# A change to a kernel

A Trainium2 kernel in raw Bass. Each change is traced through the code before it is run; then its result is given, and at the end why.

## The inputs

From the reference program:

~~~python
D_MODEL = 1024
BATCH = 1
SEQ = 256
DEPTH = 2
HEAD_DIM = 64
ROPE_THETA = 500000.0
ROPE_FRAC = 4
EPS = 1e-6
Q_BLOCK = 128
A_WIDTH = D_MODEL // 2
A_GROUPS = 4
A_GDIM = A_WIDTH // A_GROUPS
A_CHUNK = 128
B_HEADS = 8
B_QK_DIM = 32
B_V_DIM = 2 * B_QK_DIM
B_WIDTH = B_HEADS * B_V_DIM
C_WIDTH = D_MODEL // 2
C_KERNEL = 31
D_HEADS = 8
D_KV_GROUPS = 2
D_WIDTH = D_HEADS * HEAD_DIM
CMP_BLOCK = 32
CMP_STRIDE = 16
CMP_HIDDEN = 2 * HEAD_DIM
SLC_BLOCK = 64
SLC_TOPK = 16
WINDOW = 512
MEM_TOKENS = 256
M_HEADS = 4
M_WIDTH = M_HEADS * HEAD_DIM
MIX_WIDTH = A_WIDTH + B_WIDTH + M_WIDTH
EVEN_SPLITS = (A_WIDTH, A_WIDTH, A_WIDTH,
               2 * B_HEADS * B_QK_DIM, 2 * B_HEADS * B_QK_DIM, B_WIDTH, B_WIDTH,
               M_WIDTH, M_WIDTH)
ODD_SPLITS = (C_WIDTH, C_WIDTH, C_WIDTH,
              D_WIDTH, 6 * D_KV_GROUPS * HEAD_DIM, 3 * D_HEADS, D_WIDTH,
              M_WIDTH, M_WIDTH)
EVEN_IN = sum(EVEN_SPLITS)
ODD_IN = sum(ODD_SPLITS)
DEPTH_2 = 1
def setup_inputs(seed=0):
    out = dict(first_inputs(seed))
    for name, value in second_inputs(seed + 1).items():
        if name != "x":
            out[name + "_2"] = value
    return out
def setup_inputs(seed=0):
    import zlib
    import numpy as np
    out = dict(_drawn_inputs(seed))
    spreads = {}
    factors = {'mem_norm': 8.0,
     'l0_a_vnorm': 5.371,
     'l0_b_qnorm': 3.176,
     'l0_b_knorm': 3.023,
     'l0_b_lk1': 3.407,
     'l0_b_lq2': 200.0,
     'l0_b_subln': 3.843,
     'l0_m_qnorm': 8.0,
     'l0_m_knorm': 8.0,
     'l1_c_conv_b': 4.896,
     'l1_c_norm': 3.642,
     'l1_d_qnorm': 8.0,
     'l1_d_knorm': 8.0,
     'l1_d_cmp_pos_k': 21.539,
     'l1_d_cmp_pos_v': 31.072,
     'l1_m_qnorm': 8.0,
     'l1_m_knorm': 8.0,
     'norm1_w_2': 4.024,
     'merge_gate_b_2': 8.0,
     'ret_gn_w_2': 21.809,
     'lru_conv_b_2': 20.762,
     'lru_b_r_2': 49.715,
     'lru_b_i_2': 41.483,
     'norm2_w_2': 13.13,
     'ffn_conv_b_2': 19.313,
     'norm_f_w_2': 22.813}
    for name, (base, spread) in spreads.items():
        noise = np.random.default_rng([zlib.crc32(name.encode()), seed]).standard_normal(out[name].shape)
        drawn = base * np.exp(spread * noise) if base else spread * noise
        out[name] = __import__('jax').numpy.asarray(drawn.astype(out[name].dtype))
    for name, factor in factors.items():
        out[name] = (out[name] * factor).astype(out[name].dtype)
    return out
~~~

## The kernel

This version passes the check below. Parts that the changes do not touch are left out, as marked.

~~~python
from contextlib import ExitStack
import numpy as np
import concourse.bass as bass
from concourse import mybir
F32 = mybir.dt.float32
F32R = mybir.dt.float32r
I32 = mybir.dt.int32
ALU = mybir.AluOpType
ACT = mybir.ActivationFunctionType
AX_X = mybir.AxisListType.X
P = 128
S = 256
T = S // P
D = 1024
KT = D // P
CH = 512
HC = CH // 2
HALF = KT * HC
QUARTER = HALF // 2
LO_COLS = 256
# ... lines 21 to 23 left out
LEAD = 2
# ... lines 25 to 34 left out
FFN_STEPS = 6
EARLY = [("ident", P), ("causal", 3 * P), ("tril_t", P), ("cos0", 2 * 4), ("sin0", 2 * 4),
         ("mem_norm", KT), ("l0_norm", KT), ("a_vnorm", 512), ("a_bs", 4), ("a_ws_t", 512),
         ("b_qnorm", 32), ("b_knorm", 32), ("b_lq1", 32), ("b_lk1", 32), ("b_lq2", 32), ("b_lk2", 32),
         ("b_subln", 64), ("m0_qnorm", 64), ("m0_knorm", 64), ("m1_qnorm", 64), ("m1_knorm", 64),
         ("l1_norm", KT), ("cos1", 2 * 8), ("sin1", 2 * 8), ("cos_cmp", 8), ("sin_cmp", 8),
         ("cmp_mask", 2 * 16), ("cmp_valid", 2), ("conv_w", 4 * 31), ("conv_b", 4), ("c_norm", 512),
         ("d_qnorm", 64), ("d_knorm", 64), ("cmp_pos", 32), ("cmp_w2", 128), ("inv_freq", 64)]
LATE = [("norm1", KT), ("decay", RET_HEADS * 3 * P), ("ret_gn", KT), ("merge_b", 2 * KT), ("lru_conv_w", KT * 4),
        ("lru_conv_b", KT), ("lru_b_r", KT), ("lru_b_i", KT), ("lru_lambda", KT), ("norm2", KT),
        ("ffn_conv_w", 24 * 3), ("ffn_conv_b", 24), ("norm_f", D)]
def offsets(spec):
    out, at = {}, 0
    for name, width in spec:
        out[name] = (at, width)
        at += width
# ... lines 51 to 68 stand in the diff
        self.index = {n: i for i, n in enumerate(names)}
        self.after = {}
        assert len(self.index) == len(names)
    def slot(self, name):
        return self.index[name] % len(self.full)
    def claim(self, eng, name):
        turn = self.index[name] // len(self.full)
        if turn > 0:
            eng.wait_ge(self.free[self.slot(name)], turn)
    def arrived(self, eng, name):
        eng.wait_ge(self.full[self.slot(name)], self.index[name] // len(self.full) + 1)
    def read(self, eng, name):
        eng.wait_ge(self.free[self.slot(name)], self.index[name] // len(self.full) + 1)
    def filled(self, ins, name):
        ins.then_inc(self.full[self.slot(name)], 1)
    def freed(self, ins, name, eng):
        ins.then_inc(self.free[self.slot(name)], 1)
        self.read(eng, name)
class Milestones:
    def __init__(self, sem, names):
        self.sem, self.names, self.done = sem, names, 0
    def mark(self, ins, name, eng):
        assert self.names[self.done] == name, (self.names[self.done], name)
        self.done += 1
        ins.then_inc(self.sem, 1)
        eng.wait_ge(self.sem, self.done)
    def wait(self, eng, name):
        eng.wait_ge(self.sem, self.names.index(name) + 1)
class Chain:
    def __init__(self, eng, sem):
        self.eng, self.sem, self.count = eng, sem, 0
    def __call__(self, ins):
        self.count += 1
        ins.then_inc(self.sem, 1)
        self.eng.wait_ge(self.sem, self.count)
class Unit:
# ... lines 105 to 117 left out
    def cols(self, t, kb):
        at = self.keys[0] * t + P * kb
# ... lines 120 to 127 left out
    before = fill_after(i - 1, n) // KT if i else 0
    return range(before, fill_after(i, n) // KT)
def xpose_names():
# ... lines 131 to 137 left out
    out += [f"x2_{j}" for j in range(4)] + ["rq0", "rq1", "rk0", "rk1"] + [("ret", h) for h in range(RET_HEADS)]
    out += [f"ret_y{j}" for j in range(4)] + [f"x3_{j}" for j in range(4)]
    return out
def proj_names():
    out = []
    for b in ["kv0", "b_q", "b_k", "m_qg0", "b_v"] + L0_FILL + ["out0"] + \
# ... lines 144 to 151 stand in the diff
    return out
def build(nc, early_d, late_d, positions_d, x_d, mem_d, blocks_d, out_d):
    e_at, e_width = offsets(EARLY)
# ... lines 155 to 161 stand in the diff
        def sem(name):
            return ctx.enter_context(nc.semaphore(name))
        x = sb("x", [P, T, D])
        h_rows = sb("h_rows", [P, T, D])
        rows = sb("rows", [P, T, 4096])
        with ExitStack() as first_layers:
            h_whole, y_whole = ([first_layers.enter_context(nc.sbuf_tensor(n, [P, KT, S], F32))]
                                for n in ("h_whole", "y_whole"))
            mem_t = [first_layers.enter_context(nc.sbuf_tensor("mem_t", [P, KT, S], F32))]
            w_whole = first_layers.enter_context(nc.sbuf_tensor("w_whole", [P, WHOLE_SLOTS, HALF], F32))
# ... lines 172 to 177 stand in the diff
        attention = sb("attention", [P, 3584])
        mkv = attention[:, 0:2048].rearrange("p (l t n) -> p l t n", l=2, t=T)
        mk_t = attention[:, 2048:3072].rearrange("p (l a s) -> p l a s", l=2, a=2)
# ... lines 181 to 185 left out
        half_bias = sb("half_bias", [P, 4 * KT])
        decay_coef = sb("decay_coef", [P, 2, KT])
        lam_exp_in = sb("lam_exp_in", [P, KT])
# ... lines 189 to 217 left out
        psum = ctx.enter_context(nc.psum_tensor("psum", [P, 8, 512], F32))
        PROJ_BANK, SCORE_BANK, XPOSE_BANK = 0, 2, 5
        def E(name, rows_=P):
            at, width = e_at[name]
            return early[0:rows_, at:at + width]
        def L(name):
            at, width = l_at[name]
            return late[:, at:at + width]
        def out_tile(i):
# ... lines 227 to 247 stand in the diff
                     xpose_names())
        n_units = len(UNITS0) + len(UNITS1)
        score = Ring([sem(f"score_full{i}") for i in range(3)], [sem(f"score_free{i}") for i in range(3)],
# ... lines 251 to 255 left out
        normed = Milestones(sem("normed"), ["mem", "x0", "mk0", "q", "k", "mq0", "a_v", "y_m0", "y_a0", "y_b",
# ... lines 257 to 261 left out
        mean_ready = Milestones(sem("mean_ready"), [n for n, _ in NORMS])
        rstd_ready = Milestones(sem("rstd_ready"), [n for n, _ in NORMS])
        squares = Milestones(sem("squares"), ["mem", "x0", "x1", "x2", "x3", "final"])
        lam_dots = sem("lam_dots")
        lam_exp = sem("lam_exp")
        gate_m = Milestones(sem("gate_m"), [0, 1])
        fill_act = Milestones(sem("fill_act"), [(0, k, p) for p in range(8) for k in (("square", "tanh") if p < 4 else ("tanh",))] +
                              [(1, "tanh", p) for p in range(4, 8)])
        fill_poly = Milestones(sem("fill_poly"), [(0, p) for p in range(4)])
        ws_ready = sem("ws_ready")
        rest_done = sem("rest_done")
        x_ready = Milestones(sem("x_ready"), ["x1", "x2", "x3", "final"])
        gates_tanh = sem("gates_tanh")
        hid_tanh = Milestones(sem("hid_tanh"), ["k", "v"])
# ... lines 276 to 290 left out
        stored = sem("stored")
        def wait_half(eng, half):
# ... lines 293 to 298 stand in the diff
            return w[q // 2 % SPLIT_SLOTS][:, q % 2 * QUARTER:(q % 2 + 1) * QUARTER]
# ... lines 300 to 305 stand in the diff
        def slot_left(eng, part):
            if part > 0:
                last = max(j for j in whole_done if j % WHOLE_SLOTS == part - 1)
                eng.wait_ge(*whole_done[last])
            else:
                eng.wait_ge(*whole_done[whole_index[("kv1", 1)]])
        def out_ring(c):
            return (proj, PROJ_BANK) if c < 2 else (score, SCORE_BANK)
        def turned(eng, *names):
            for name in names:
                xpose.read(eng, name)
        def chunk_read(eng, name):
            for half in range(2):
                proj.read(eng, (name, half))
# ... lines 320 to 323 left out
        def conv_tap(f, tap):
            return E("conv_w")[:, 31 * f + tap:31 * f + tap + 1], conv_in[f][:, tap:tap + S], conv_out[:, f, :]
# ... lines 326 to 336 stand in the diff
                wait_half(pe, half)
# ... lines 338 to 343 stand in the diff
                return begun[0] if begun[0] else -LEAD
            def fill(ring, mm, name):
                ring.filled(mm, name)
                ring.after[name] = level()
# ... lines 348 to 355 left out
            def pick(pair, *at):
                return [part[at] for part in pair]
            def rows_piece(name, half, src, cols=HC):
                proj.claim(pe, (name, half))
                begin((name, half))
                w = half_view((name, half))
# ... lines 362 to 368 stand in the diff
                            ends((name, half), *full_value(proj, (name, half)))
                        if k % 2 == 1:
                            yield
            def features_piece(name, half, src):
                proj.claim(pe, (name, half))
                begin((name, half))
                w = half_view((name, half))
                for a in range(2):
# ... lines 377 to 383 stand in the diff
                        if k % 2 == 1:
                            yield
            def project(name, src, cols=(HC, HC)):
                for half in range(2):
                    for _ in rows_piece(name, half, src, cols[half]):
                        pass
            def keep_clock(ring, bank, name, n):
                ring.claim(pe, name)
                for _ in range(n):
                    nc.tensor.matmul(psum[:, bank + ring.slot(name), 0:S], ident, early[:, 0:S], start=True, stop=True)
            def turn_pair(name, tiles):
                xpose.claim(pe, name)
                bank = psum[:, XPOSE_BANK + xpose.slot(name), :]
                for j in range(2):
                    for t in range(T):
                        at = j * S + t * P
# ... lines 400 to 558 left out
            src_full.wait(pe, "cmp")
# ... lines 560 to 587 left out
            for c in range(2):
                for g in range(2):
                    at = (2 * c + g) * 64
# ... lines 591 to 634 left out
            for j in range(4):
                turn_pair(f"x2_{j}", lambda a, t: h_rows[:, t, (2 * j + a) * P:(2 * j + a + 1) * P])
            keep_clock(proj, PROJ_BANK, ("x_lru0", 0), 4)
            turned(pe, "x2_2", "x2_3")
            def project_features(name, src):
                for half in range(2):
                    for _ in features_piece(name, half, src):
                        pass
            project_features("x_lru0", h_t)
            project_features("x_lru1", h_t)
            project("r_q", h_t)
            project("r_k", h_t)
            project_features("y_lru0", h_t)
            project_features("y_lru1", h_t)
            for c, name in enumerate(("rq", "rk")):
# ... lines 650 to 656 stand in the diff
            for b in range(4):
                for c, name in enumerate("ri"):
                    use = (f"lru_{name}", b)
                    proj.claim(pe, use)
                    bank = psum[:, PROJ_BANK + proj.slot(use), :]
                    for j in range(2):
# ... lines 663 to 674 stand in the diff
            def retention_scores(h):
                i = n_units + h
                score.claim(pe, i)
# ... lines 678 to 691 left out
            for h in range(RET_HEADS):
# ... lines 693 to 695 left out
                if h == 1:
                    project("g_ret0", h_t)
            project("g_ret1", h_t)
            for name in MIX_ORDER[0:4]:
                project_features(name, h_t)
# ... lines 701 to 715 stand in the diff
                turn_pair(f"x3_{j}", lambda a, t: h_rows[:, t, (2 * j + a) * P:(2 * j + a + 1) * P])
            keep_clock(proj, PROJ_BANK, ("up_g0", 0), 4)
            turned(pe, "x3_2", "x3_3")
            def ffn_down(i):
                for h in range(2):
                    src_lo.wait(pe, f"ffn{2 * i + h}")
                    begin((f"down{i}", h))
                    w = half_view((f"down{i}", h), D)
                    for k in range(2):
                        for t in range(T):
                            for half in range(2):
                                mm = products(psum[:, 4 + 2 * t + half, :],
                                              pick(y_t, slice(None), 4 * (i % 2) + 2 * h + k, slice(t * P, (t + 1) * P)),
                                              pick(w, slice(None), k, slice(half * CH, (half + 1) * CH)),
# ... lines 730 to 732 left out
            for i in range(FFN_STEPS):
                project_features(f"up_g{i}", h_t)
                project_features(f"up_v{i}", h_t)
                if i >= 1:
                    ffn_down(i - 1)
            ffn_down(FFN_STEPS - 1)
        @block_.sync
        def _(sp):
            sp.dma_start(rows[:, :, 0:D], mem_d.rearrange("(t p) d -> p t d", p=P)).then_inc(loaded["mem"], 16)
            sp.dma_start(early[:, :], early_d).then_inc(loaded["early"], 16)
            sp.dma_start(x[:, :, :], x_d.rearrange("(t p) d -> p t d", p=P)).then_inc(loaded["x"], 16)
            sp.dma_start(positions[:, :], positions_d).then_inc(loaded["positions"], 16)
            for j in range(len(WHOLE)):
                if j >= WHOLE_SLOTS:
                    sp.wait_ge(*whole_done[j - WHOLE_SLOTS])
# ... lines 748 to 758 stand in the diff
        @block_.scalar
        def _(act):
            link = Chain(act, act_chain)
            split = [0]
            def split_to(n):
                while split[0] < min(n, len(HALVES)):
                    j = split[0]
                    if j >= SPLIT_SLOTS:
                        act.wait_ge(*half_done[j - SPLIT_SLOTS])
                    else:
                        slot_left(act, 2 * j)
                    for q in (2 * j, 2 * j + 1):
                        act.wait_ge(quarter_landed[q % RAW_SLOTS], 16 * (q // RAW_SLOTS + 1))
                        nc.scalar.activation(split_part(w_hi, q), raw[:, q % RAW_SLOTS, :],
                                             ACT.Copy).then_inc(w_hi_ready, 1)
                    split[0] += 1
            def arrive(ring, name):
                split_to(ring.after[name] + LEAD)
                ring.arrived(act, name)
            def settle(ring, name):
                split_to(ring.after[name] + LEAD)
# ... lines 780 to 785 stand in the diff
                if isinstance(gain, float):
                    ins = nc.scalar.activation(dst, bank.rearrange("p (a s) -> p a s", a=2), ACT.Copy, scale=gain)
                else:
                    for a in range(2):
                        ins = nc.scalar.activation(dst[:, a, :], bank[:, a * S:(a + 1) * S], ACT.Copy,
                                                   scale=gain[:, a:a + 1])
                src_hi.mark(ins, name, act)
            def source(name, dst, gain):
                arrive(xpose, name)
                bank = psum[:, XPOSE_BANK + xpose.slot(name), :]
                if isinstance(gain, float):
                    ins = nc.scalar.activation(dst, bank.rearrange("p (a s) -> p a s", a=2), ACT.Copy, scale=gain)
# ... lines 798 to 808 left out
            def upper(name, dst, src):
                src_full.wait(act, name)
                src_hi.mark(nc.scalar.activation(dst, src, ACT.Copy), name, act)
# ... lines 812 to 818 left out
            def copy_chunk(name, dst, cols=(HC, HC)):
                for half in range(2):
                    arrive(proj, (name, half))
                    c = slice(half * HC, half * HC + cols[half])
                    proj.freed(nc.scalar.activation(
                        dst[:, :, c], bank_of((name, half)).rearrange("p (t n) -> p t n", t=T)[:, :, 0:cols[half]],
                        ACT.Copy), (name, half), act)
# ... lines 826 to 834 left out
            def unit_evac(i, u):
# ... lines 836 to 841 left out
                nc.scalar.activation(probs_t[0:keys, i % 2, 0:n], psum[0:keys, XPOSE_BANK + xpose.slot(("unit", i)), 0:n],
                                     ACT.Copy).then_inc(probs_in, 1)
# ... lines 844 to 927 left out
            sources_hi("x2_", h_t, L("norm1"))
            def copy_features(name, c0, i0, func=ACT.Copy):
                for half in range(2):
                    arrive(proj, (name, half))
                    proj.freed(nc.scalar.activation(pair_of(c0, i0 + half),
                                                    bank_of((name, half)), func),
# ... lines 934 to 936 left out
            act.wait_ge(lam_neg_exp, 1)
            copy_features("x_lru0", 3072, 0)
# ... lines 939 to 945 stand in the diff
            for b in range(4):
                for c, name in enumerate("ri"):
                    use = (f"lru_{name}", b)
                    arrive(proj, use)
                    if name == "i" and b >= 2:
                        act.wait_ge(lru_in, b - 1)
                    for j in range(2):
                        f = 2 * b + j
                        dst = tile_of(3072, f) if name == "r" else act_tmp[:, b % 2, j * S:(j + 1) * S]
                        ins = nc.scalar.activation(dst, psum[:, PROJ_BANK + proj.slot(use), j * S:(j + 1) * S],
                                                   ACT.Tanh, scale=0.5, bias=half_bias[:, c * KT + f:c * KT + f + 1])
                    proj.freed(ins, use, act)
                for j in range(2):
                    f = 2 * b + j
                    link(nc.scalar.activation(tile_of(0, f), tile_of(3072, f), ACT.Exp,
                                              scale=decay_coef[:, 1, f:f + 1], bias=decay_coef[:, 1, f:f + 1]))
                    ins = nc.scalar.activation(tile_of(3072, f), tile_of(3072, f), ACT.Tanh,
# ... lines 963 to 975 stand in the diff
                    ins = nc.scalar.activation(h_rows[:, t, S * h:S * (h + 1)],
                                               psum[:, XPOSE_BANK + xpose.slot(("ret", h)), t * S:(t + 1) * S],
                                               ACT.Identity, accum_out=head_sums[:, t, h:h + 1])
                xpose.freed(ins, ("ret", h), act)
            for b in range(2):
                for half in range(2):
                    n = 2 * b + half
                    use = (f"g_ret{b}", half)
                    arrive(proj, use)
                    if n >= 2:
                        settle(proj, (f"g_ret{b - 1}", half))
                    nc.scalar.activation(act_tmp[:, n % 2, :], bank_of(use), ACT.Tanh, scale=0.5).then_inc(g_tanh, 1)
                    act.wait_ge(g_tanh, n + 1)
# ... lines 989 to 994 stand in the diff
                    arrive(proj, use)
                    for a in range(2):
                        f = 4 * b + 2 * half + a
                        ins = nc.scalar.activation(
                            tile_of((1024, 2048)[c], f), bank_of(use)[:, a * S:(a + 1) * S], ACT.Tanh,
                            scale=0.5, bias=half_bias[:, (2 + c) * KT + f:(2 + c) * KT + f + 1])
# ... lines 1001 to 1009 stand in the diff
            sources_hi("x3_", h_t, L("norm2"))
            for i in range(FFN_STEPS):
                for half in range(2):
                    split_to(proj.after[(f"up_g{i}", half)] + LEAD)
                    act.wait_ge(conv_gate, 2 * i + half + 1)
                    part = rows[:, i % 2, 512 * half:512 * (half + 1)]
                    nc.scalar.activation(part, part, ACT.Gelu_apprx_tanh).then_inc(conv_gelu, 1)
                    act.wait_ge(conv_gelu, 2 * i + half + 1)
                for half in range(2):
                    split_to(proj.after[(f"up_v{i}", half)] + LEAD)
                    upper(f"ffn{2 * i + half}",
                          y_t[0][:, 4 * (i % 2) + 2 * half:4 * (i % 2) + 2 * half + 2, :].rearrange("p k s -> p (k s)"),
                          rows[:, i % 2, 1024 + 512 * half:1024 + 512 * (half + 1)])
            split_to(len(HALVES))
# ... lines 1024 to 1026 left out
        def _(vec):
            link = Chain(vec, vec_chain)
            V = nc.vector
            split = [0]
            def split_to(n):
                split[0] = max(split[0], min(n, len(HALVES)))
            def arrive(ring, name):
                split_to(ring.after[name] + LEAD)
                ring.arrived(vec, name)
# ... lines 1036 to 1041 left out
            def bank_of(use):
                return psum[:, PROJ_BANK + proj.slot(use), :]
            def by_tokens(ap):
                return ap.rearrange("p (t n) -> p t n", t=T)
            def source_lo(name, pair, k, gain):
                arrive(xpose, name)
                src_hi.wait(vec, name)
# ... lines 1049 to 1069 left out
            def lower(name, pair, at, src):
                src_hi.wait(vec, name)
                src_lo.mark(V.tensor_tensor(pair[1][at], src, pair[0][at].bitcast(F32), ALU.subtract), name, vec)
# ... lines 1073 to 1195 left out
            def unit_out(i, u, dst, factor, first):
# ... lines 1197 to 1203 left out
                part = dst[:, :, 64 * u.head:64 * (u.head + 1)]
# ... lines 1205 to 1265 left out
            def residual(layer):
                for c in range(4):
# ... lines 1268 to 1270 left out
                    part = x[:, :, c * HC:(c + 1) * HC]
# ... lines 1272 to 1286 left out
            for g in range(2):
                for jh in range(2):
                    at = g * S + 16 * jh
# ... lines 1290 to 1342 left out
            def piece1(p):
# ... lines 1344 to 1355 left out
                else:
                    at = 2048 if name == "c_g" else 2560
# ... lines 1358 to 1419 left out
            V.tensor_copy(lam_exp_in[:, :], scratch[:, 4 * KT:5 * KT]).then_inc(lam_neg, 1)
# ... lines 1421 to 1432 left out
            link(V.scalar_tensor_tensor(acc, acc, 2.0, scratch[:, 5 * KT:6 * KT], ALU.mult, ALU.add))
            link(V.tensor_scalar(decay_coef[:, 0, :], acc, 4.0, None, ALU.mult))
            V.tensor_scalar(decay_coef[:, 1, :], acc, -4.0, None, ALU.mult).then_inc(lru_coef, 1)
# ... lines 1436 to 1443 stand in the diff
                    for f in range(4 * b, 4 * b + 4):
                        w = L("lru_conv_w")[:, 4 * f + 3 - lag:4 * f + 4 - lag]
                        if lag == 0:
                            ins = V.tensor_scalar(xc(f), tile_of(3072, f), w, L("lru_conv_b")[:, f:f + 1],
                                                  ALU.mult, ALU.add)
                        else:
                            ins = V.scalar_tensor_tensor(xc(f)[:, lag:], tile_of(3072, f)[:, 0:S - lag], w,
                                                         xc(f)[:, lag:], ALU.mult, ALU.add)
                    if (b, lag) != (1, 3):
                        link(ins)
            src_full.mark(ins, "xc", vec)
            vec.wait_ge(sin_ready, 1)
            wide = [rows[:, j // 2, 1024 + 512 * (j % 2):1536 + 512 * (j % 2)] for j in range(4)]
# ... lines 1457 to 1463 stand in the diff
            for b in range(4):
                split_to(proj.after[("lru_i", b)] + LEAD)
                vec.wait_ge(lru_exp, b + 1)
                th = rows[:, b // 2, 3072 + 512 * (b % 2):3072 + 512 * (b % 2 + 1)]
                xin = h_rows[:, b // 2, 512 * (b % 2):512 * (b % 2 + 1)]
# ... lines 1469 to 1477 left out
            def decayed(h):
                i = n_units + h
                arrive(score, i)
                if h >= 2:
                    arrive(xpose, ("ret", h - 2))
                score.freed(V.tensor_tensor(probs_t[:, h % 2, 0:3 * P], psum[:, SCORE_BANK + score.slot(i), 0:3 * P],
# ... lines 1484 to 1489 left out
            chunk_settled("y_lru1")
            chunk_settled("y_lru0")
            for f in range(KT):
                ins = V.tensor_tensor(tile_of(3072, f), tile_of(3072, f), xc(f), ALU.mult)
            link(ins)
            for f in range(KT):
# ... lines 1496 to 1505 stand in the diff
                settle(xpose, ("ret", h))
            def retention_gate(b):
                for half in range(2):
                    n = 2 * b + half
                    use = (f"g_ret{b}", half)
                    arrive(proj, use)
                    vec.wait_ge(g_tanh, n + 1)
                    dst = rows[:, :, 2048 + 512 * b + HC * half:2048 + 512 * b + HC * (half + 1)]
                    proj.freed(V.scalar_tensor_tensor(dst, by_tokens(act_tmp[:, n % 2, :]), 1.0,
                                                      by_tokens(bank_of(use)), ALU.add, ALU.mult), use, vec)
# ... lines 1516 to 1526 left out
            normed.mark(V.tensor_tensor(h_rows[:, :, :], h_rows[:, :, :], rows[:, :, 2048:3072], ALU.mult), "g_ret", vec)
            sources_lo("ret_y", h_t, L("ret_gn"))
            for name, c0 in (("lru_o", 2048), ("ret_o", 1024)):
                for b in range(2):
                    for half in range(2):
                        use = (f"{name}{b}", half)
                        arrive(proj, use)
                        i = 2 * b + half
                        part = pair_of(c0, i)
# ... lines 1536 to 1544 stand in the diff
                    arrive(proj, use)
                    part = x[:, :, b * CH + half * HC:b * CH + (half + 1) * HC]
                    proj.freed(V.scalar_tensor_tensor(part, by_tokens(bank_of(use)), 0.5, part, ALU.mult, ALU.add),
                               use, vec)
            x_ready.mark(V.memset(lam_tmp[:, 7:8], 0.0), "x3", vec)
            norm_rows("x3", x, h_rows)
            sources_lo("x3_", h_t, L("norm2"))
            for i in range(FFN_STEPS):
                for half in range(2):
                    use = (f"up_g{i}", half)
                    arrive(proj, use)
# ... lines 1556 to 1586 left out
            vec.wait_ge(down_done, 2 * FFN_STEPS)
            for t in range(T):
                for half in range(2):
                    part = x[:, t, half * CH:(half + 1) * CH]
# ... lines 1591 to 1598 left out
        def _(pool):
            link = Chain(pool, pool_chain)
            split = [0]
            def split_to(n):
                while split[0] < min(n, len(HALVES)):
                    j = split[0]
                    for q in (2 * j, 2 * j + 1):
                        pool.wait_ge(w_hi_ready, q + 1)
                        if j < SPLIT_SLOTS:
                            slot_left(pool, 2 * j + 1)
                        lo, full, hi = split_part(w_lo, q), raw[:, q % RAW_SLOTS, :], split_part(w_hi, q)
                        for c in range(0, QUARTER, LO_COLS):
                            at = slice(c, c + LO_COLS)
                            ins = nc.gpsimd.tensor_tensor(lo[:, at], full[:, at], hi[:, at].bitcast(F32), ALU.subtract)
                        ins.then_inc(w_lo_ready, 1)
                    split[0] += 1
            link(nc.gpsimd.memset(minus_half[:, :], -0.5))
            def conv_steps():
                products_ = rope_tmp[:, :, :].rearrange("p (b a) s -> p b (a s)", b=2)
                for tap in range(31):
                    w, src, dst = conv_tap(CONV_POOL, tap)
                    part = dst if tap == 0 else products_[:, tap % 2, :]
# ... lines 1621 to 1623 left out
                    elif tap == 30:
                        nc.gpsimd.tensor_tensor(dst, dst, part, ALU.add).then_inc(conv_sums, 1)
# ... lines 1626 to 1641 left out
def layout(inputs):
# ... lines 1643 to 1695 left out
    def half(name, h):
        if name in ready:
            return ready[name][:, h * HALF:(h + 1) * HALF]
        w = blocks[name]
        if name.endswith("_r"):
            return tiles(w)
        if name.startswith("down"):
            return tiles(w[h * HC:(h + 1) * HC])
        w = w[:, h * HC:(h + 1) * HC]
        if w.shape[1] < HC:
            w = np.concatenate([w, np.zeros((D, HC - w.shape[1]), np.float32)], 1)
        return tiles(w)
    w0, w_out = f["l0_w_in"], f["l0_w_out"]
    blocks = {"kv0": f["l0_m_wkv"], "kv1": f["l1_m_wkv"], "a_u": w0[:, 0:512], "a_v": w0[:, 512:1024],
# ... lines 1710 to 1721 left out
    for n, at in (("r_q", 0), ("r_k", 512), ("r_v0", 1024), ("r_v1", 1536), ("g_ret0", 2048), ("g_ret1", 2560),
                  ("x_lru0", 3072), ("x_lru1", 3584), ("y_lru0", 4096), ("y_lru1", 4608), ("gate_r0", 5120),
                  ("gate_r1", 5632), ("gate_l0", 6144), ("gate_l1", 6656)):
        blocks[n] = w2[:, at:at + CH]
    for b in range(2):
        for n, w in (("ret_o", "w_ret_o_2"), ("lru_o", "w_lru_o_2"), ("mix_out", "w_out_2")):
            blocks[f"{n}{b}"] = f[w][0][:, b * CH:(b + 1) * CH]
    for i in range(FFN_STEPS):
        blocks[f"up_g{i}"] = f["ffn_w_up_2"][0][:, i * CH:(i + 1) * CH]
        blocks[f"up_v{i}"] = f["ffn_w_up_2"][0][:, FFN_STEPS * CH + i * CH:FFN_STEPS * CH + (i + 1) * CH]
        blocks[f"down{i}"] = f["ffn_w_down_2"][0][i * CH:(i + 1) * CH]
    lru_w = np.concatenate([f[n][0].reshape(4, 2, P, S).transpose(2, 0, 1, 3).reshape(P, -1)
                            for n in ("lru_w_r_2", "lru_w_i_2")], 1)
    ready = {"cmp_w1": cmp_w1, "lru_w": lru_w}
    for l in range(2):
# ... lines 1737 to 1743 stand in the diff
    import concourse.bacc as bacc
    from concourse.bass_utils import run_bass_kernel_spmd
    arrays = layout(inputs)
    nc = bacc.Bacc("TRN2", target_bir_lowering=False, num_devices=1)
    aps = {n: nc.dram_tensor(f"in_{n}", a.shape, mybir.dt.from_np(a.dtype), kind="ExternalInput").ap()
           for n, a in arrays.items()}
    out = nc.dram_tensor("out_x", (S, D), F32, kind="ExternalOutput").ap()
    build(nc, aps["early"], aps["late"], aps["positions"], aps["x"], aps["mem"], aps["blocks"], out)
    r = run_bass_kernel_spmd(nc, [{f"in_{n}": a for n, a in arrays.items()}], core_ids=[0])
    return r.results[0]["out_x"].reshape(1, S, D)
~~~

## The check

Each version is built for the chip and then run in the instruction-level simulator with its race detector on. The run must end, and the outputs must be finite and agree with the reference within bounds. A version can fail by a data race, a semaphore race, a deadlock, NaN or inf, wrong values, a read of memory that it has not written, or a refusal by the build. The simulator fills memory that was never written with NaN and refuses most reads of bytes that still belong to an earlier tile. The race detector takes semaphore waits and drains, with what follows from them, as order. Queue order serves between TensorE's matmuls and transposes, except in the row-tile case below; on another engine it does not order a compute instruction's write after an earlier compute instruction's read, whatever the distance. It also counts as data races, when nothing orders them, two engines on one PSUM bank and 32-partition quadrant, reads included; two matmuls from different row tiles of one tiling mode into one bank and quadrant; and two Pool instructions in which different Q7 cores both read or both write the same 16 partitions, the cores being counted from each operand's start partition. A wait on an engine's compute instruction covers its earlier compute instructions. Most reads of SBUF or PSUM bytes last written under another tensor's name are refused, padding included.

## Change 1, to the kernel above

~~~diff
--- before.py
+++ after.py
@@ -51,18 +51,22 @@
     return out, at
 L0_FILL = ["a_v", "a_u", "a_g", "b_g"]
 L1_FILL = ["c_b", "c_a", "c_g", "d_g"]
-MIX_ORDER = ["gate_r0", "gate_l0", "gate_r1", "gate_l1", "lru_o0", "lru_o1", "ret_o0", "ret_o1"]
+MIX_ORDER = ["gate_r0", "gate_r1", "gate_l0", "gate_l1", "lru_o0", "lru_o1", "ret_o0", "ret_o1"]
 def out_halves(layer):
     return [(f"out{layer}_r", 0)] + [(f"out{layer}", c) for c in range(4)]
 def both(names):
     return [(n, h) for n in names for h in range(2)]
 WHOLE = (both(["kv0", "b_q", "b_k", "m_qg0", "b_v"] + L0_FILL) + out_halves(0)
          + both(["kv1", "d_q", "dkv1", "dkv2", "cmp_w1", "m_qg1"] + L1_FILL) + out_halves(1))
-HALVES = (both(["x_lru0", "x_lru1", "r_q", "r_k", "y_lru0", "y_lru1", "lru_w", "r_v0", "r_v1", "g_ret0", "g_ret1"]
-                 + MIX_ORDER + ["mix_out0", "mix_out1"])
+HALVES = (both(["x_lru0", "x_lru1", "r_q", "r_k", "y_lru0", "y_lru1", "r_v0", "r_v1", "g_ret0", "g_ret1"]
+                 + MIX_ORDER[0:4] + ["ret_o0", "ret_o1"])
           + both([f"{n}{i}" for i in range(FFN_STEPS) for n in ("up_g", "up_v")][0:2])
           + [h for i in range(1, FFN_STEPS) for h in both([f"up_g{i}", f"up_v{i}", f"down{i - 1}"])]
           + both([f"down{FFN_STEPS - 1}"]))
+LATE_WHOLE = both(["lru_w", "lru_o0", "lru_o1", "mix_out0", "mix_out1"])
+LATE_WHOLE_SLOTS = 2
+LATE_BESIDE = {("r_q", 0): (0, 1), ("g_ret1", 0): (2, 3), ("ret_o0", 1): (4,), ("ret_o1", 0): (5,), ("ret_o1", 1): (6, 7),
+               ("up_g0", 1): (8, 9)}
 class Ring:
     def __init__(self, full, free, names):
         self.full, self.free, self.names = full, free, names
@@ -144,8 +148,9 @@
             ["kv1", "d_q", "dkv1", "dkv2", "m_qg1"] + L1_FILL + ["out1"] + \
             ["x_lru0", "x_lru1", "r_q", "r_k", "y_lru0", "y_lru1"]:
         out += both([b])
-    out += [(f"lru_{n}", b) for b in range(4) for n in "ri"]
-    for b in ["r_v0", "r_v1", "g_ret0", "g_ret1"] + MIX_ORDER + ["mix_out0", "mix_out1"]:
+    for b in range(4):
+        out += [("lru_r", b), ("lru_i", b), (f"r_v{b // 2}", b % 2)]
+    for b in ["g_ret0", "g_ret1"] + MIX_ORDER + ["mix_out0", "mix_out1"]:
         out += both([b])
     for i in range(FFN_STEPS):
         out += both([f"up_g{i}", f"up_v{i}"])
@@ -155,7 +160,8 @@
     l_at, l_width = offsets(LATE)
     half_index = {h: i for i, h in enumerate(HALVES)}
     whole_index = {h: i for i, h in enumerate(WHOLE)}
-    half_done, whole_done = {}, {}
+    late_index = {h: i for i, h in enumerate(LATE_WHOLE)}
+    half_done, whole_done, late_done = {}, {}, {}
     with ExitStack() as ctx:
         def sb(name, shape, dt=F32):
             return ctx.enter_context(nc.sbuf_tensor(name, shape, dt))
@@ -172,6 +178,8 @@
         h_t = (sb("h_hi", [P, KT, S], F32R), sb("h_lo", [P, KT, S], F32R))
         w_parts = [sb(f"w_{n}{i}", [P, HALF], F32R) for i in range(SPLIT_SLOTS) for n in ("hi", "lo")]
         w_hi, w_lo = w_parts[0::2], w_parts[1::2]
+        with ExitStack() as block_2:
+            w_late = block_2.enter_context(nc.sbuf_tensor("w_late", [P, LATE_WHOLE_SLOTS, HALF], F32))
         y_t = (sb("y_hi", [P, KT, S], F32R), sb("y_lo", [P, KT, S], F32R))
         raw = sb("raw", [P, RAW_SLOTS, QUARTER])
         early = sb("early", [P, e_width])
@@ -227,21 +235,23 @@
             return psum[:, XPOSE_BANK + xpose.slot(("unit", i)), 0:T * 64].rearrange("p (t d) -> p t d", t=T)
         def tile_of(c0, f):
             return rows[:, f // 4, c0 + S * (f % 4):c0 + S * (f % 4 + 1)]
+        def tile_of_rows(base, f):
+            return base[:, f // 4, S * (f % 4):S * (f % 4 + 1)]
         def pair_of(c0, i):
             return rows[:, i // 2, c0 + 512 * (i % 2):c0 + 512 * (i % 2 + 1)]
         ident = E("ident")
         ws_masked = E("a_ws_t")
         loaded = {n: sem(f"{n}_loaded") for n in ("early", "mem", "x", "positions", "late")}
         quarter_landed = [sem(f"quarter_landed{i}") for i in range(RAW_SLOTS)]
+        late_landed = [sem(f"late_landed{i}") for i in range(LATE_WHOLE_SLOTS)]
         whole_landed = [sem(f"whole_landed{i}") for i in range(WHOLE_SLOTS)]
         w_hi_ready = sem("w_hi_ready")
         w_lo_ready = sem("w_lo_ready")
-        SRC = ([f"x2_{j}" for j in range(4)] + ["xc", "lru_y"] + [f"ret_y{j}" for j in range(4)]
-               + [f"mix{i}" for i in range(4)]
+        SRC = ([f"x2_{j}" for j in range(4)] + [f"ret_y{j}" for j in range(4)]
                + [f"x3_{j}" for j in range(4)] + [f"ffn{j}" for j in range(2 * FFN_STEPS)])
         src_full = Milestones(sem("src_full"), ["cmp", "xc", "lru_y"] + [f"mix{i}" for i in range(4)]
                               + [f"ffn{j}" for j in range(2 * FFN_STEPS)])
-        src_lo = Milestones(sem("src_lo"), src_full.names[1:])
+        src_lo = Milestones(sem("src_lo"), [f"ffn{j}" for j in range(2 * FFN_STEPS)])
         src_hi = Milestones(sem("src_hi"), SRC)
         proj = Ring([sem(f"proj_full{i}") for i in range(2)], [sem(f"proj_free{i}") for i in range(2)], proj_names())
         xpose = Ring([sem(f"xpose_full{i}") for i in range(3)], [sem(f"xpose_free{i}") for i in range(3)],
@@ -293,6 +303,9 @@
             if half in whole_index:
                 turn, i = divmod(whole_index[half], WHOLE_SLOTS)
                 eng.wait_ge(whole_landed[i], 32 * (turn + 1))
+            elif half in late_index:
+                turn, i = divmod(late_index[half], LATE_WHOLE_SLOTS)
+                eng.wait_ge(late_landed[i], 32 * (turn + 1))
             else:
                 eng.wait_ge(w_lo_ready, 2 * (half_index[half] + 1))
         def split_part(w, q):
@@ -300,6 +313,8 @@
         def half_view(half, cols=HC):
             if half in whole_index:
                 parts = [w_whole[:, whole_index[half] % WHOLE_SLOTS, :]]
+            elif half in late_index:
+                parts = [w_late[:, late_index[half] % LATE_WHOLE_SLOTS, :]]
             else:
                 parts = [w[half_index[half] % SPLIT_SLOTS][:, :] for w in (w_hi, w_lo)]
             return [w.rearrange("p (k n) -> p k n", n=cols) for w in parts]
@@ -326,11 +341,14 @@
         block_ = ctx.enter_context(nc.Block())
         @block_.tensor
         def _(pe):
-            begun, begun_whole = [0], [0]
+            begun, begun_whole, begun_late = [0], [0], [0]
             def begin(half):
                 if half in whole_index:
                     assert whole_index[half] == begun_whole[0]
                     begun_whole[0] += 1
+                elif half in late_index:
+                    assert late_index[half] == begun_late[0]
+                    begun_late[0] += 1
                 else:
                     assert half_index[half] == begun[0]
                     begun[0] += 1
@@ -338,6 +356,8 @@
             def ends(half, sem_, value):
                 if half in whole_index:
                     whole_done[whole_index[half]] = (sem_, value)
+                elif half in late_index:
+                    late_done[late_index[half]] = (sem_, value)
                 else:
                     half_done[half_index[half]] = (sem_, value)
             def level():
@@ -362,7 +382,7 @@
                 for t in range(T):
                     for k in range(KT):
                         mm = products(psum[:, PROJ_BANK + proj.slot((name, half)), t * HC:t * HC + cols],
-                                      pick(src, slice(None), k, slice(t * P, (t + 1) * P)),
+                                      src(k, t) if callable(src) else pick(src, slice(None), k, slice(t * P, (t + 1) * P)),
                                       pick(w, slice(None), k, slice(0, cols)), k == 0, k == KT - 1)
                         if t == T - 1 and k == KT - 1:
                             fill(proj, mm, (name, half))
@@ -377,7 +397,8 @@
                     for k in range(KT):
                         mm = products(psum[:, PROJ_BANK + proj.slot((name, half)), a * S:(a + 1) * S],
                                       pick(w, slice(None), k, slice(a * P, (a + 1) * P)),
-                                      pick(src, slice(None), k, slice(None)), k == 0, k == KT - 1)
+                                      src(k) if callable(src) else pick(src, slice(None), k, slice(None)),
+                                      k == 0, k == KT - 1)
                         if a == 1 and k == KT - 1:
                             fill(proj, mm, (name, half))
                             ends((name, half), *full_value(proj, (name, half)))
@@ -650,7 +671,7 @@
                 normed.wait(pe, name)
                 for j in range(2):
                     turn_pair(f"{name}{j}", lambda a, t: rows[:, t, c * 512 + (2 * j + a) * P:c * 512 + (2 * j + a + 1) * P])
-            src_lo.wait(pe, "xc")
+            src_full.wait(pe, "xc")
             begin(("lru_w", 0))
             begin(("lru_w", 1))
             lru_w = [[part.rearrange("p (b k) j -> p b k j", b=4) for part in half_view(("lru_w", c))] for c in range(2)]
@@ -663,12 +684,11 @@
                         for k in range(2):
                             mm = products(bank[:, j * S:(j + 1) * S],
                                           pick(lru_w[c], slice(None), b, k, slice(j * P, (j + 1) * P)),
-                                          pick(y_t, slice(None), 2 * b + k, slice(None)), k == 0, k == 1)
+                                          [tile_of_rows(h_rows, 2 * b + k)], k == 0, k == 1)
                     fill(proj, mm, use)
-                    proj.after[use] -= 1
                     ends(("lru_w", c), *full_value(proj, use))
-            project("r_v0", h_t)
-            project("r_v1", h_t)
+                for _ in rows_piece(f"r_v{b // 2}", b % 2, h_t):
+                    pass
             turned(pe, "rq0", "rq1", "rk0", "rk1")
             chunk_read(pe, "r_v0")
             chunk_read(pe, "r_v1")
@@ -701,15 +721,16 @@
             normed.wait(pe, "g_ret")
             for j in range(4):
                 turn_pair(f"ret_y{j}", lambda a, t: h_rows[:, t, (2 * j + a) * P:(2 * j + a + 1) * P])
-            src_lo.wait(pe, "lru_y")
-            project_features("lru_o0", y_t)
-            project_features("lru_o1", y_t)
+            src_full.wait(pe, "lru_y")
+            project_features("lru_o0", lambda k: [tile_of(3072, k)])
+            project_features("lru_o1", lambda k: [tile_of(3072, k)])
             turned(pe, "ret_y2", "ret_y3")
             project_features("ret_o0", h_t)
             project_features("ret_o1", h_t)
-            src_lo.wait(pe, "mix3")
-            project("mix_out0", y_t)
-            project("mix_out1", y_t)
+            src_full.wait(pe, "mix3")
+            mixed = lambda k, t: [tile_of(1024, k)[:, t * P:(t + 1) * P]]
+            project("mix_out0", mixed)
+            project("mix_out1", mixed)
             keep_clock(xpose, XPOSE_BANK, "x3_0", 10)
             normed.wait(pe, "x3")
             for j in range(4):
@@ -748,11 +769,22 @@
                 for n in range(2):
                     sp.dma_start(w_whole[:, j % WHOLE_SLOTS, n * QUARTER:(n + 1) * QUARTER],
                                  blocks_d[2 * j + n]).then_inc(whole_landed[j % WHOLE_SLOTS], 16)
+            def load_late(j):
+                if j >= LATE_WHOLE_SLOTS:
+                    sp.wait_ge(*late_done[j - LATE_WHOLE_SLOTS])
+                for n in range(2):
+                    sp.dma_start(w_late[:, j % LATE_WHOLE_SLOTS, n * QUARTER:(n + 1) * QUARTER],
+                                 blocks_d[2 * (len(WHOLE) + len(HALVES) + j) + n]
+                                 ).then_inc(late_landed[j % LATE_WHOLE_SLOTS], 16)
+            late_at = {half_index[h]: js for h, js in LATE_BESIDE.items()}
             for q in range(2 * len(HALVES)):
                 if q >= RAW_SLOTS:
                     sp.wait_ge(w_lo_ready, q - RAW_SLOTS + 1)
                 sp.dma_start(raw[:, q % RAW_SLOTS, :],
                              blocks_d[2 * len(WHOLE) + q]).then_inc(quarter_landed[q % RAW_SLOTS], 16)
+                if q % 2 == 1:
+                    for j in late_at.get(q // 2, ()):
+                        load_late(j)
             sp.wait_ge(out_ready, 1)
             sp.dma_start(out_d.rearrange("(t p) d -> p t d", p=P), h_rows[:, :, :]).then_inc(stored, 16)
             sp.wait_ge(stored, 16)
@@ -780,6 +812,8 @@
                 ring.read(act, name)
             def bank_of(use):
                 return psum[:, PROJ_BANK + proj.slot(use), :]
+            def by_tokens(ap):
+                return ap.rearrange("p (t n) -> p t n", t=T)
             def source_hi(name, dst, gain):
                 arrive(xpose, name)
                 bank = psum[:, XPOSE_BANK + xpose.slot(name), :]
@@ -939,7 +973,6 @@
             copy_features("x_lru1", 3072, 2)
             copy_chunk("r_q", rows[:, :, 0:512])
             copy_chunk("r_k", rows[:, :, 512:1024])
-            upper("xc", y_t[0][:, :, :], h_rows[:, :, :].rearrange("p t (k s) -> p (t k) s", s=S))
             copy_features("y_lru0", 2048, 0, ACT.Gelu_apprx_tanh)
             copy_features("y_lru1", 2048, 2, ACT.Gelu_apprx_tanh)
             act.wait_ge(lru_coef, 1)
@@ -963,13 +996,15 @@
                                                scale=decay_coef[:, 0, f:f + 1], bias=decay_coef[:, 0, f:f + 1])
                 ins.then_inc(lru_exp, 1)
                 act.wait_ge(lru_exp, b + 1)
-            copy_chunk("r_v0", rows[:, :, 1024:1536])
-            copy_chunk("r_v1", rows[:, :, 1536:2048])
+                use = (f"r_v{b // 2}", b % 2)
+                arrive(proj, use)
+                proj.freed(nc.scalar.activation(rows[:, :, 1024 + HC * b:1024 + HC * (b + 1)], by_tokens(bank_of(use)),
+                                                ACT.Copy), use, act)
+            split_to(proj.after[("r_v1", 1)] + LEAD + 1)
             act.wait_ge(lru_ratio, 1)
             nc.scalar.activation(rows[:, :, 3072:4096], rows[:, :, 3072:4096], ACT.Sqrt, scale=0.25).then_inc(lru_root, 1)
             act.wait_ge(lru_root, 1)
-            upper("lru_y", y_t[0][:, :, :], h_rows[:, :, :].rearrange("p t (k s) -> p (t k) s", s=S))
-            src_lo.wait(act, "lru_y")
+            src_full.wait(act, "lru_y")
             for h in range(RET_HEADS):
                 arrive(xpose, ("ret", h))
                 for t in range(T):
@@ -989,6 +1024,7 @@
             for name in MIX_ORDER[0:4]:
                 c, b = int(name[5] == "l"), int(name[6])
                 if name == "gate_l0":
+                    split_to(proj.after[("gate_r1", 1)] + LEAD + 1)
                     normed.wait(act, "g_ret")
                 for half in range(2):
                     use = (name, half)
@@ -1001,9 +1037,6 @@
                     proj.freed(ins, use, act)
             for j in range(4):
                 source_hi(f"ret_y{j}", h_t[0][:, 2 * j:2 * j + 2, :], L("ret_gn")[:, 2 * j:2 * j + 2])
-            for i in range(4):
-                split_to(proj.after[(f"ret_o{i // 2}", i % 2)] + LEAD)
-                upper(f"mix{i}", y_t[0][:, 2 * i:2 * i + 2, :].rearrange("p k s -> p (k s)"), pair_of(1024, i))
             split_to(proj.after[("mix_out1", 1)] + LEAD)
             x_ready.wait(act, "x3")
             square_sums("x3", x)
@@ -1436,8 +1469,6 @@
             vec.wait_ge(lru_coef, 1)
             def xc(f):
                 return h_rows[:, f // 4, S * (f % 4):S * (f % 4 + 1)]
-            all_tiles = h_rows[:, :, :].rearrange("p t (k s) -> p (t k) s", s=S)
-            every = (slice(None),) * 3
             for b in range(2):
                 chunk_settled(f"x_lru{b}")
                 for lag in range(4):
@@ -1457,7 +1488,6 @@
             for c, name in enumerate(("rq", "rk")):
                 chunk_settled("r_" + name[1])
                 normed.mark(rope(heads(rows, c * 512, 4, P), cos2[:, :], sin2[:, :], 64, wide), name, vec)
-            lower("xc", y_t, every, all_tiles)
             for c, (name, dst) in enumerate((("rq", q_t), ("rk", k_t))):
                 for j in range(2):
                     turn_in(f"{name}{j}", dst[:, 2 * j:2 * j + 2, :])
@@ -1496,10 +1526,9 @@
                 ins = V.tensor_tensor_scan(xc(f), tile_of(0, f), tile_of(3072, f), 0.0, ALU.mult, ALU.add)
             link(ins)
             for f in range(KT):
-                ins = V.tensor_tensor(xc(f), xc(f), tile_of(2048, f), ALU.mult)
+                ins = V.tensor_tensor(tile_of(3072, f), xc(f), tile_of(2048, f), ALU.mult)
             src_full.mark(ins, "lru_y", vec)
             chunk_settled("r_v1")
-            lower("lru_y", y_t, every, all_tiles)
             for h in range(2, RET_HEADS):
                 decayed(h)
             for h in range(RET_HEADS):
@@ -1536,9 +1565,6 @@
                         proj.freed(V.scalar_tensor_tensor(part, part, 1.0, bank_of(use), ALU.add, ALU.mult), use, vec)
                         if name == "ret_o":
                             src_full.mark(V.tensor_tensor(part, part, pair_of(2048, i), ALU.add), f"mix{i}", vec)
-                            src_hi.wait(vec, f"mix{i}")
-                            at = (slice(None), slice(2 * i, 2 * i + 2), slice(None))
-                            lower(f"mix{i}", y_t, at, part.rearrange("p (k s) -> p k s", k=2))
             for b in range(2):
                 for half in range(2):
                     use = (f"mix_out{b}", half)
@@ -1737,7 +1763,7 @@
         w = f[f"l{l}_w_out"]
         blocks[f"out{l}_r"], blocks[f"out{l}"] = w[D:], w[:D]
     return {"early": pack(EARLY, e), "late": pack(LATE, late),
-            "blocks": np.stack([q for h in WHOLE + HALVES for q in np.split(half(*h), 2, axis=1)]),
+            "blocks": np.stack([q for h in WHOLE + HALVES + LATE_WHOLE for q in np.split(half(*h), 2, axis=1)]),
             "x": f["x"].reshape(S, D), "mem": f["mem"].reshape(S, D),
             "positions": np.ascontiguousarray(f["positions_2"].reshape(T, P).T)}
 def kernel(**inputs):
~~~

### Trace

1. The diff in order.
 - MIX_ORDER swaps gate_r1 and gate_l0. HALVES loses lru_w, lru_o and mix_out. LATE_WHOLE has ten unsplit halves in 2 slots, loaded beside the halves named in LATE_BESIDE.
 - `proj_names` interleaves r_v pieces with lru_r and lru_i.
 - `w_late` is [P, 2, HALF] F32, released before `y_t` is allocated.
 - New `late_landed` semaphores; SRC and `src_lo` are shortened; `wait_half`, `half_view`, `begin` and `ends` gain late branches.
 - Both piece functions accept a callable source.
 - PE reads xc from h_rows, lru_y from rows 3072:4096 and mix from rows 1024:2048, in F32.
 - `sp` gains `load_late`.
 - Act and vector lose the upper and lower copies. Act evacuates r_v inside the lru loop and gains two `LEAD + 1` splits.
 - `blocks` appends LATE_WHOLE.

2. Indices. HALVES: x_lru 0-3, r_q 4-5, r_k 6-7, y_lru 8-11, r_v 12-15, g_ret 16-19, gates 20-27, ret_o 28-31, up_g0 32-33. PE calls them in that order, with r_v0,0 to r_v1,1 one per b, so `assert half_index[half] == begun[0]` holds. The late order is lru_w, lru_o0, lru_o1, mix_out0, mix_out1, which is also PE order. `2 * (len(WHOLE) + len(HALVES) + j) + n` matches the stack in `layout`.

3. Proj ring. Names run lru_r0, lru_i0, r_v0,0, lru_r1 and so on. PE claims in that order; act arrives and frees in that order with `proj.freed(..., use, act)`. The slot alternates, and each claim waits for the use two earlier, which act frees first. The removed `proj.after[use] -= 1` compensated for two lru_w begins counted in `begun`; they are no longer counted. lru_r0 now has after = 12.

4. Is each late byte landed before PE reads it? Every load is two DMAs of +16, and the wait is `32 * (turn + 1)` on the slot's own semaphore. Slot 0 carries j = 0, 2, 4, 6, 8 and the last wait is 160. Load j first waits `late_done[j - 2]`, a PE fill made after the previous full wait, so no increment of a later turn can fill an earlier wait. For lru_w the stored value is overwritten per b, ending at lru_r,3 and lru_i,3, the true last readers. The tensor block is traced before sync, so the entries exist.

5. Can `sp` stall in a cycle on a late wait?
 - Loads 2 and 3 follow half 18 and need lru_i,3, for which PE needs halves up to 14. Those are already queued.
 - Load 4 follows half 29 and needs lru_o0,0, for which PE needs gates up to 27 and load 2.
 - Load 5 follows half 30 and needs lru_o0,1. Loads 6 and 7 follow half 31 and need lru_o1, which uses loads 4 and 5.
 - Loads 8 and 9 follow half 33 and need mix_out0, which uses loads 6 and 7 and halves up to 31.

 In each case the awaited work uses only earlier loads.

6. Act's splitting during this. After the gates it has split to 30. Its next splits come from `split_to(proj.after[("mix_out1", 1)] + LEAD)` = 34. Half 33's raw quarters are issued before load 8. Each split waits for a half SPLIT_SLOTS back, at most ret_o1, and PE reaches ret_o without needing act again after the ret_y sources. The two extra splits go to 16 + 3 = 19 and 24 + 3 = 27; halves 18 and 26 have raw data queued ahead of any blocking late load. No cycle appears.

7. Does `w_late` clobber something live? It shares its place with `y_t`, 2 x 8 KiB in each. The first y_t writes are now ffn0, after `src_full` ffn0, which follows x3, which follows vector's arrival on mix_out1,1, PE's last w_late read. y_t bytes are written as y_t before ffn_down reads them.

8. The other end: loads 0 and 1 have no `slot_left` of their own, and whether the place lies under `first_layers` depends on the slot counts. They follow q = 9, which waits `w_lo_ready >= 10 - RAW_SLOTS`. SPLIT_SLOTS, WHOLE_SLOTS and RAW_SLOTS are on lines left out. The printed `return begun[0] if begun[0] else -LEAD` makes `arrive` split nothing before x_lru0 begins; x_lru0's arrival follows the x2 sources and so all of out1. An explicit early split could only stand in unseen lines. This stays the main residue.

9. xc. PE waits `src_full` xc, whose last conv instruction follows linked ones. It reads `tile_of_rows(h_rows, 2 * b + k)`: b = 0 gives tiles 0 and 1, b = 3 gives tiles 6 and 7. Vector's `xin` for b is the same range, but it is touched after `lru_exp >= b + 1`, which act raises after lru_i,b is full. PE's reads are done by then.

10. Removed waits on act. `upper("xc")` carried `src_full.wait(act, "xc")`, which guarded the Tanh into tile_of(3072) against conv's reads. Now act arrives on lru_r,0, filled after PE's own xc wait, so the order remains by transitivity.

11. r_v now lands in rows 1024:2048 earlier. Rope's `wide` scratch lies there. PE waits normed rq and rk before the lru loop, so the r_v fill follows rope's last use. b = 2 writes 1536:1792, r_v1 half 0, as before.

12. lru_y. The scans read tile_of(3072) and are linked; the product then overwrites tile_of(3072), with the mark on the last product. Act writes h_rows only after `src_full.wait(act, "lru_y")`, so xc's readers have finished. No printed write between then and lru_o goes to rows 3072:4096; the rest of the retention norm is left out.

13. Gate order. gate_r1 now precedes the `normed` g_ret wait. It writes rows[:, 1, 1024:2048], old r_v, whose PE readers finished before act's arrivals on every ("ret", h). The gate_l writes to 2048 still come after the wait. Mix: PE waits mix3 and reads tile_of(1024, k) in F32, four marks having been made in order.

14. Operands. Whole weights already go through `products` as one-part lists; here both sides are F32 one-part lists, [P, 128] against [P, 256]. The Trainium skill's SBUF page says all engines read SBUF, so reading rows directly is legal. Full F32 in place of split parts does not lose accuracy.

15. Weighing: the riskiest new access is the first `w_late` DMA, should it go over the first layers' storage. What would close it on the printed lines is the `w_lo_ready` wait, with `arrive` splitting nothing before x_lru0 begins. No certain fault was found, so a pass is expected, with a data race as the main alternative.

Verdict before the run: it passes the check (chance of passing: 69 in 100).

### Result

The version passed the check. It also gave the right result on a Trainium2 chip.

## Why change 1 passed

A near version deadlocked:

~~~text
DeadlockException: Deadlock detected!
simulate(): machine quiescent with 31 timeline(s) still parked — deadlock:
  core 0 I-3347: parked on SemWait { wait: SyncWait { sync_type: semaphore, id: 130, ant_name: Some("xpose_free2"), wait_mode: sem_ge_imm, wait_value: Some(35), wait_reg: None }, receive_overhead_ns: 29 }
  core 0 I-5518: parked on SemWait { wait: SyncWait { sync_type: semaphore, id: 121, ant_name: Some("proj_full0"), wait_mode: sem_ge_imm, wait_value: Some(39), wait_reg: None }, receive_overhead_ns: 0 }
[cut]
~~~

From that version to this one:

~~~diff
--- before.py
+++ after.py
@@ -52,5 +52,5 @@
 L0_FILL = ["a_v", "a_u", "a_g", "b_g"]
 L1_FILL = ["c_b", "c_a", "c_g", "d_g"]
-MIX_ORDER = ["gate_r0", "gate_l0", "gate_r1", "gate_l1", "lru_o0", "lru_o1", "ret_o0", "ret_o1"]
+MIX_ORDER = ["gate_r0", "gate_r1", "gate_l0", "gate_l1", "lru_o0", "lru_o1", "ret_o0", "ret_o1"]
 def out_halves(layer):
     return [(f"out{layer}_r", 0)] + [(f"out{layer}", c) for c in range(4)]
@@ -66,6 +66,6 @@
 LATE_WHOLE = both(["lru_w", "lru_o0", "lru_o1", "mix_out0", "mix_out1"])
 LATE_WHOLE_SLOTS = 2
-LATE_BESIDE = {("r_q", 0): (0, 1), ("g_ret1", 0): (2, 3), ("ret_o0", 0): (4,), ("ret_o0", 1): (5,), ("ret_o1", 0): (6,),
-               ("ret_o1", 1): (7,), ("up_g0", 0): (8,), ("up_g0", 1): (9,)}
+LATE_BESIDE = {("r_q", 0): (0, 1), ("g_ret1", 0): (2, 3), ("ret_o0", 1): (4,), ("ret_o1", 0): (5,), ("ret_o1", 1): (6, 7),
+               ("up_g0", 1): (8, 9)}
 class Ring:
     def __init__(self, full, free, names):
@@ -1001,4 +1001,5 @@
                 proj.freed(nc.scalar.activation(rows[:, :, 1024 + HC * b:1024 + HC * (b + 1)], by_tokens(bank_of(use)),
                                                 ACT.Copy), use, act)
+            split_to(proj.after[("r_v1", 1)] + LEAD + 1)
             act.wait_ge(lru_ratio, 1)
             nc.scalar.activation(rows[:, :, 3072:4096], rows[:, :, 3072:4096], ACT.Sqrt, scale=0.25).then_inc(lru_root, 1)
@@ -1024,4 +1025,5 @@
                 c, b = int(name[5] == "l"), int(name[6])
                 if name == "gate_l0":
+                    split_to(proj.after[("gate_r1", 1)] + LEAD + 1)
                     normed.wait(act, "g_ret")
                 for half in range(2):
~~~

The riskiest place is where `sp` stops for a late load while `act` still needs raw data queued behind it. When `act` arrives on `("gate_l1", 1)`, `begun` is 28, so `split_to(ring.after[name] + LEAD)` asks for 30, that is, halves 28 and 29. Only after that do the `ret_y` sources free the transpose banks.

The near version put load 4 beside `("ret_o0", 0)`, half 28. `load_late(4)` waits `late_done[2]`, the fill of `("lru_o0", 0)`. The quarters of half 29 stood behind that wait. `act` cannot split half 29, so it never reaches its `ret_y0` source, the bank of `ret_y0` is never freed, and PE stops at the claim for `ret_y3`, before `lru_o0`.

The message fits. `proj_full0` at 39 is ring index 76, which is `("lru_o0", 0)`: 52 names before the lru loop, 12 in it, 4 for `g_ret`, 8 for the gates. The parked instruction is `sp`'s wait in `load_late(4)`: the vector comes to that name only after its `ret_y` sources, which wait for `act`. `xpose_free2` at 35 is likely PE's claim; the transpose ring's early names are left out.

Here `("ret_o0", 1): (4,)` issues both quarters of half 29 before the wait. The rule comes from the code: `sp` runs its waits in program order.

The trace in hindsight. The forecast was right. Steps 5 and 6 decided it: load 4 after half 29 and `act` split to 30 after the gates are the two numbers that rule the cycle out, though the trace never said that one half earlier would close it. Step 6 holds only for `ret_o0` in "PE reaches ret_o without needing act again after the ret_y sources": the split to 30 covers only halves 28 and 29, so `ret_o1`, halves 30 and 31, still needs the splits in the later `split_to(...)` to 34. Those quarters come before loads 6 and 7, and load 5, which stands ahead of half 31, waits only for `("lru_o0", 1)`, so the outcome stands. Step 6 is also false in that half 26 is "queued ahead of any blocking late load": its quarters stand behind loads 2 and 3, but the `lru_r` and `lru_i` fills that these await are done before PE begins the gates. Step 8 rested on left-out slot counts and lines, and step 12 left out part of the retention norm; the pass settles both for the checker, and the chip gave the right result.

To carry over. When a queue that streams data for one consumer gains a blocking load in between, compare the furthest item each engine's lookahead demands before the awaited event with the last item queued ahead of the wait.
